# A change to a kernel

A Trainium2 kernel in Tile. Each change is traced through the code before it is run; then its result is given, and at the end why.

## The inputs

From the reference program:

~~~python
D_MODEL = 2048
BATCH = 1
SEQ = 256
DEPTH = 1
MIX_WIDTH = D_MODEL
DIFF_WIDTH = MIX_WIDTH // 2
MLA_WIDTH = MIX_WIDTH - DIFF_WIDTH
DIFF_HEAD_DIM = 64
DIFF_V_DIM = 2 * DIFF_HEAD_DIM
DIFF_HEADS = DIFF_WIDTH // DIFF_V_DIM
DIFF_ROT_DIM = DIFF_HEAD_DIM // 4
ROPE_THETA = 500000.0
LAMBDA_INIT_STD = 0.1
MLA_V_DIM = 128
MLA_HEADS = MLA_WIDTH // MLA_V_DIM
MLA_NOPE_DIM = 128
MLA_ROPE_DIM = 64
MLA_ROPE_THETA = 10000.0
Q_LORA_RANK = D_MODEL // 4
KV_LORA_RANK = D_MODEL // 8
D_FF = 4 * D_MODEL
Q_BLOCK = 128
NORM_EPS = 1e-6
N_MOD = 6
DIFF_Q_COLS = DIFF_HEADS * 2 * DIFF_HEAD_DIM
DIFF_K_COLS = DIFF_HEADS * 2 * DIFF_HEAD_DIM
DIFF_V_COLS = DIFF_HEADS * DIFF_V_DIM
IN_COLS = DIFF_Q_COLS + DIFF_K_COLS + DIFF_V_COLS + Q_LORA_RANK + KV_LORA_RANK + MLA_ROPE_DIM
kernel_name = "hybrid_diffattn_mla_sqrelu_adaln_encoder"
~~~

The reference program's inputs, by name, type and shape:

~~~text
x: float32 [1, 256, 2048]
c: float32 [1, 2048]
positions: int32 [1, 256]
w_ada: float32 [1, 2048, 12288]
b_ada: float32 [1, 12288]
g_norm_mix: float32 [1, 2048]
w_in: float32 [1, 2048, 3904]
lambda_q1: float32 [1, 64]
lambda_k1: float32 [1, 64]
lambda_q2: float32 [1, 64]
lambda_k2: float32 [1, 64]
g_diff_sub: float32 [1, 128]
g_q_a: float32 [1, 512]
w_q_b: float32 [1, 512, 1536]
g_kv_a: float32 [1, 256]
w_kv_b: float32 [1, 256, 2048]
w_out: float32 [1, 2048, 2048]
g_norm_ffn: float32 [1, 2048]
w_ff1: float32 [1, 2048, 8192]
w_ff2: float32 [1, 8192, 2048]
g_final: float32 [2048]
~~~

## The kernel

This version passes the check below. Parts that the changes do not touch are left out, as marked.

~~~python
from contextlib import ExitStack
import numpy as np
import concourse.bass as bass
import concourse.tile as tile
from concourse import mybir
from concourse.bass_isa import ReduceOp
from concourse.masks import make_identity
from concourse._compat import with_exitstack
F32 = mybir.dt.float32
F32R = mybir.dt.float32r
I32 = mybir.dt.int32
AF = mybir.ActivationFunctionType
ALU = mybir.AluOpType
AX = mybir.AxisListType
P = 128
D = 2048
S = 256
T = S // P
KT = D // P
H = 8
DH = 64
DV = 128
ROT = 16
RH = ROT // 2
QL = 512
KVL = 256
NOPE = 128
ROPE = 64
DFF = 8192
QK_COLS = 2 * H * DV
V_COLS = H * DV
LAT = QL + KVL + ROPE
IN_COLS = QK_COLS + V_COLS + LAT
EPS = 1e-6
LAMBDA_INIT = 0.8 - 0.6 * float(np.exp(-0.3 * 0))
GROUPS = ((0, 2), (2, 4), (6, 4), (10, 6))
ADA_AHEAD = 1.3
RAW_BUFS = 5
W_BUFS = 4
TWO_PI = 2.0 * np.pi
INV_2PI = float(np.float32(1.0 / TWO_PI))
RND = 12582912.0
PI_LO = float(np.nextafter(np.float32(np.pi), np.float32(0)))
HALF_PI_HI = float(np.float32(np.pi / 2))
HALF_PI_LO = float(np.float32(np.pi / 2 - HALF_PI_HI))
def _pieces():
    out, rest = [], TWO_PI
    for _ in range(3):
        m, e = np.frexp(rest)
        piece = float(np.ldexp(np.floor(m * 256.0) / 256.0, e))
        out.append(piece)
        rest -= piece
    out.append(float(np.float32(rest)))
    return out
PIECES = _pieces()
@with_exitstack
def encoder_layer(ctx: ExitStack, tc: tile.TileContext, x, c, positions, w_ada, b_ada, g_norm_mix, w_in,
                  lq1, lk1, lq2, lk2, g_diff_sub, g_q_a, w_q_b, g_kv_a, w_kv_b, w_out,
                  g_norm_ffn, w_ff1, w_ff2, g_final, consts, out):
    nc = tc.nc
    v, s, g, pe, sy = nc.vector, nc.scalar, nc.gpsimd, nc.tensor, nc.sync
    def kview(w):
        return w.rearrange("(kt p) n -> p kt n", p=P)
    w_ada_v, w_in_v, w_q_v, w_kv_v = kview(w_ada), kview(w_in), kview(w_q_b), kview(w_kv_b)
    w_out_v, w_ff1_v, w_ff2_v = kview(w_out), kview(w_ff1), kview(w_ff2)
    const = ctx.enter_context(tc.tile_pool(name="const", bufs=1))
    wp = ctx.enter_context(tc.tile_pool(name="wp", bufs=1))
    act = ctx.enter_context(tc.tile_pool(name="act", bufs=1))
    small = ctx.enter_context(tc.tile_pool(name="small", bufs=4))
    ps_stack = ctx.enter_context(ExitStack())
    psum = ps_stack.enter_context(tc.tile_pool(name="psum", bufs=4, space=bass.MemoryType.PSUM))
    cur = {"psum": psum, "mm": 4, "at": 4}
    def bank(name, tag="at"):
        return cur["psum"].tile([P, 512], F32, tag=tag, name=name, bufs=cur[tag])
    def raw_tile(shape, name):
        return wp.tile(shape, F32, tag="raw", name=name, bufs=RAW_BUFS)
    def split(shape, src, name):
        hi = wp.tile(shape, F32R, tag="hi", name=name + "_hi", bufs=W_BUFS)
        lo = wp.tile(shape, F32R, tag="lo", name=name + "_lo", bufs=W_BUFS)
        s.copy(hi, src)
        v.tensor_tensor(lo, src, hi.bitcast(F32), ALU.subtract)
        return hi, lo
    def rstd_of(ss, n, name, eps=EPS):
        w = ss.shape[-1]
        ms = small.tile([P, w], F32, tag=f"ms{w}", name=name + "_ms")
        v.tensor_scalar(ms, ss, 1.0 / n, eps, op0=ALU.mult, op1=ALU.add)
        r = small.tile([P, w], F32, tag=f"rs{w}", name=name + "_rs")
        g.tensor_tensor(r, ms, mhalf[:, 0:w], ALU.pow)
        return r
    def run(*streams):
        todo = [[0.0, i, w, it] for i, (w, it) in enumerate(streams)]
        while todo:
            todo.sort(key=lambda e: (e[0], e[1]))
            e = todo[0]
            try:
                e[0] += next(e[3]) / e[2]
            except StopIteration:
                todo.pop(0)
    def chain(*its):
        for it in its:
            yield from it
    ident = const.tile([P, P], F32, name="ident")
    make_identity(nc, ident)
    ones = const.tile([P, P], F32, name="ones")
    g.memset(ones, 1.0)
    mhalf = const.tile([P, 16], F32, name="mhalf")
    g.memset(mhalf, -0.5)
    def load_x(name):
        tiles = [act.tile([P, D], F32, tag=f"x{t}", name=f"{name}{t}") for t in range(T)]
        for t in range(T):
            sy.dma_start(tiles[t], x[t * P:(t + 1) * P, :])
        return tiles
    cols = const.tile([P, P], F32, name="cols")
    cs = const.tile([P, KT], F32, name="cs")
    bs1 = const.tile([P, KT], F32, name="bs1")
    gsub = const.tile([P, 1], F32, name="gsub")
    nlam = const.tile([P, 1], F32, name="nlam")
    NA = S + T * RH
    trig = const.tile([P, 2, NA], F32, name="trig")
    cosT, sinT = trig[:, 0, 0:S], trig[:, 1, 0:S]
    mf = const.tile([P, 2, KT], F32, name="mf")
    col = {}
    def ccol(nm, i=0, n=1):
        return cols[:, col[nm] + i:col[nm] + i + n]
    mix_stack = ctx.enter_context(ExitStack())
    proj_pool = mix_stack.enter_context(tc.tile_pool(name="proj", bufs=1))
    qk = [proj_pool.tile([P, QK_COLS], F32, tag=f"qk{t}", name=f"qk{t}") for t in range(T)]
    dv = [proj_pool.tile([P, V_COLS], F32, tag=f"dv{t}", name=f"dv{t}") for t in range(T)]
    lat = [proj_pool.tile([P, LAT], F32, tag=f"lat{t}", name=f"lat{t}") for t in range(T)]
    p1_stack = ctx.enter_context(ExitStack())
    p1 = p1_stack.enter_context(tc.tile_pool(name="p1", bufs=1))
    xt = load_x("x_in")
    stage = p1.tile([P, P], F32, name="stage")
    rows = 0
    for nm, src, n in (("c", c, 16), ("b_shift", b_ada[0:D], 16), ("b_scale", b_ada[D:2 * D], 16),
                       ("g_mix", g_norm_mix, 16), ("g_ffn", g_norm_ffn, 16),
                       ("g_q", g_q_a, 4), ("g_kv", g_kv_a, 2), ("g_sub", g_diff_sub, 1)):
        s.dma_start(stage[rows:rows + n, :], src.rearrange("(r p) -> r p", p=P))
        col[nm] = rows
        rows += n
    pst = bank("pst")
    pe.transpose(pst[:, 0:rows], stage[0:rows, :], ident[0:rows, 0:rows])
    v.tensor_copy(cols[:, 0:rows], pst[:, 0:rows])
    cexp = small.tile([P, KT], F32, tag="cexp", name="cexp", bufs=1)
    v.tensor_scalar(cexp, ccol("c", 0, 16), -1.0, 80.0, op0=ALU.mult, op1=ALU.min)
    s.activation(cexp, cexp, AF.Exp)
    v.tensor_scalar(cexp, cexp, 1.0, None, op0=ALU.add)
    v.reciprocal(cexp, cexp)
    v.tensor_tensor(cs, cexp, ccol("c", 0, 16), ALU.mult)
    cpad = p1.tile([P, KT, 32], F32, name="cpad")
    g.memset(cpad, 0.0)
    v.tensor_copy(cpad[:, :, 0], cs)
    v.tensor_scalar(bs1, ccol("b_scale", 0, 16), 1.0, None, op0=ALU.add)
    v.tensor_scalar(gsub, ccol("g_sub"), 1.0 - LAMBDA_INIT, None, op0=ALU.mult)
    def rotary_and_lambda():
        with tc.tile_pool(name="ang", bufs=1) as ap:
            cst = ap.tile([P, 16], F32, name="cst")
            s.dma_start(cst, consts)
            posi = ap.tile([P, S + T], I32, name="posi")
            s.dma_start(posi[:, 0:S], positions.partition_broadcast(P))
            s.dma_start(posi[:, S:S + T], positions.rearrange("(t p) -> p t", p=P))
            lamv = ap.tile([P, 4, DH], F32, name="lamv")
            for i, src in enumerate((lq1, lk1, lq2, lk2)):
                s.dma_start(lamv[:, i, :], src.partition_broadcast(P))
            lprod = ap.tile([P, 2, DH], F32, name="lprod")
            v.tensor_tensor(lprod[:, 0, :], lamv[:, 0, :], lamv[:, 1, :], ALU.mult)
            v.tensor_tensor(lprod[:, 1, :], lamv[:, 2, :], lamv[:, 3, :], ALU.mult)
            lsum = ap.tile([P, 2], F32, name="lsum")
# ... lines 169 to 172 left out
            posf = ap.tile([P, S + T], F32, name="posf")
            v.tensor_copy(posf, posi)
            ang = ap.tile([P, NA], F32, name="ang")
# ... lines 176 to 179 left out
            kk = ap.tile([P, NA], F32, name="kk")
# ... lines 181 to 190 left out
            v.tensor_scalar(trig[:, 1, 0:S], trig[:, 1, 0:S], cst[:, 1:2], None, op0=ALU.mult)
    def block(w_view, k0, nk, c0, w, lhs_hi, lhs_lo, name, evac, lk0=None):
        lk0 = k0 if lk0 is None else lk0
        nh = [(0, w // 2), (w // 2, w - w // 2)]
        ps = None
        for k in range(0, nk, 2):
            raw = raw_tile([P, 2, w], f"{name}_r{k}")
            sy.dma_start(raw, w_view[:, k0 + k:k0 + k + 2, c0:c0 + w])
            wt = [split([P, w], raw[:, i, :], f"{name}_w{k + i}") for i in range(2)]
            if ps is None:
                ps = [[bank(f"{name}_p{t}{j}", "mm") for j in range(2)] for t in range(T)]
            first, last = k == 0, k + 2 >= nk
            order = [(t, i) for t in range(T) for i in range(2)] if last else \
                [(t, i) for i in range(2) for t in range(T)]
            for t, i in order:
                hi, lo = wt[i]
                sl = slice(t * P, (t + 1) * P)
                for li, (lhs, rhs) in enumerate(((lhs_hi, hi), (lhs_hi, lo), (lhs_lo, hi))):
                    for j, (n0, nw) in enumerate(nh):
                        pe.matmul(ps[t][j][:, 0:nw], lhsT=lhs[(lk0 + k + i) // 8][:, (lk0 + k + i) % 8, sl], rhs=rhs[:, n0:n0 + nw],
                                  start=(first and i == 0 and li == 0), stop=(last and i == 1 and li == 2))
            if last:
                for t in range(T):
                    for j, (n0, nw) in enumerate(nh):
                        evac(t, j, n0, nw, ps[t][j][:, 0:nw])
            yield 5.2 * w / 1024
    def ada_cols(which, k0, nk, name, hold):
        w = nk * P
        pg = bank(name + "_pg", "at")
# ... lines 220 to 229 left out
        ev = small.tile([P, 512], F32, tag="tmp", name=name + "_ev", bufs=2)
        s.copy(ev[:, 0:w], pg[:, 0:w])
        hold.append(ev)
    def ada_group(gi):
        k0, nk = GROUPS[gi]
        while nk > 0:
            n = min(nk, 4)
            yield from ada_part(k0, n)
            k0, nk = k0 + n, nk - n
    def ada_part(k0, nk):
        hold = []
# ... lines 241 to 248 left out
        md = small.tile([P, 16], F32, tag="md", name=f"md{gi}", bufs=2)
# ... lines 250 to 256 left out
        for i in range(0, nk, 2):
            hf, k = divmod(k0 + i, 8)
            sl = slice(k, k + 2)
            s.copy(hT_hi[hf][:, sl, :], xnT[hf][:, sl, :])
            v.tensor_tensor(hT_lo[hf][:, sl, :], xnT[hf][:, sl, :], hT_hi[hf][:, sl, :].bitcast(F32), ALU.subtract)
    def ada_acc(which, half, name, done):
        acc = act.tile([P, 1024], F32, tag="adah", name=f"{name}{half}", bufs=1)
        c0 = which * D + half * 1024
        g.memset(acc, 0.0)
        sy.dma_start(acc[0:1, :], b_ada[c0:c0 + 1024].unsqueeze(0))
        for k in range(0, KT, 2):
            raw = raw_tile([P, 2, 1024], f"{name}{half}_r{k}")
            sy.dma_start(raw, w_ada_v[:, k:k + 2, c0:c0 + 1024])
            for i in range(2):
                v.scalar_tensor_tensor(acc, raw[:, i, :], cs[:, k + i:k + i + 1], acc, op0=ALU.mult, op1=ALU.add)
            yield 1.0
        done(acc, half)
    def ada_gate(which, gate, name):
        def done(acc, half):
            for j in range(2):
                g.partition_all_reduce(gate[:, half * 1024 + j * 512:half * 1024 + (j + 1) * 512],
                                       acc[:, j * 512:(j + 1) * 512], P, ReduceOp.add)
        for half in range(2):
            yield from ada_acc(which, half, name, done)
    def ada_ffn(which, row, name):
        def done(acc, half):
            pcf = bank(f"{name}{half}_pc")
            for k in range(8):
                pe.matmul(pcf[:, k:k + 1], lhsT=acc[:, k * P:(k + 1) * P], rhs=ones[:, 0:1], start=True, stop=True)
            dst = mf[:, row, half * 8:half * 8 + 8]
            if row == 0:
                v.tensor_scalar(dst, pcf[:, 0:8], 1.0, None, op0=ALU.add)
                v.tensor_tensor(dst, dst, ccol("g_ffn", half * 8, 8), ALU.mult)
            else:
                v.tensor_copy(dst, pcf[:, 0:8])
        for half in range(2):
            yield from ada_acc(which, half, name, done)
    def pair(name, halves, dt=F32R):
        return [[act.tile([P, 8, S], dt, tag=f"h{hf}{part}", name=f"{name}{hf}{part}") for hf in halves]
                for part in range(2)]
    hT_hi, hT_lo = pair("hT", (0, 1))
    xnT = [act.tile([P, 8, S], F32, tag=f"n{hf}", name=f"xnT{hf}") for hf in range(2)]
    for t in range(T):
        ss = small.tile([P, 1], F32, tag="ss", name=f"ss{t}")
        s.activation(qk[t], xt[t], AF.Square, accum_out=ss)
        r = rstd_of(ss, D, f"mix{t}")
        v.tensor_scalar(qk[t], xt[t], r, None, op0=ALU.mult)
    for kp in range(0, KT, 2):
# ... lines 305 to 308 left out
        v.tensor_copy(xnT[kp // 8][:, kp % 8:kp % 8 + 2, :], pt.rearrange("p (k q) -> p k q", k=2))
    def in_block(gi, part):
        k0, nk = GROUPS[gi]
        c0, w, dst, d0 = ((QK_COLS + V_COLS, LAT, lat, 0), (2048, 1024, dv, 0), (0, 1024, qk, 0),
                          (1024, 1024, qk, 1024))[part]
        def evac(t, j, n0, nw, ps):
            dd = dst[t][:, d0 + n0:d0 + n0 + nw]
            if gi == 0:
                s.copy(dd, ps)
            else:
                v.tensor_tensor(dd, ps, dd, ALU.add)
        return block(w_in_v, k0, nk, c0, w, hT_hi, hT_lo, f"in{gi}_{c0}", evac)
    NG = len(GROUPS)
    run((1.0, ada_group(0)))
    rotary_and_lambda()
    for gi in range(NG - 1):
        k0, nk = GROUPS[gi]
        na = 2 * GROUPS[gi + 1][1]
        run((10.3 * nk, chain(*[in_block(gi, p_) for p_ in range(4)])), (na * ADA_AHEAD, ada_group(gi + 1)))
    p1_stack.close()
    at_stack = mix_stack
    at = at_stack.enter_context(tc.tile_pool(name="at", bufs=1))
    nq = QL // P
    nkv = KVL // P
    cq_hi, cq_lo = (act.tile([P, nq + nkv, S], F32R, tag=f"n{i}", name=f"cq{i}") for i in range(2))
    mla_f = act.tile([P, D], F32, tag="x0", name="mla_f")
    mla_r = act.tile([P, D], F32R, tag="x1", name="mla_r")
    kn = mla_f[:, 0:1024].rearrange("p (h q) -> p h q", h=4)
    vm = mla_f[:, 1024:2048].rearrange("p (t h e) -> p t h e", t=T, h=4)
    rw = mla_r.rearrange("p (x y k a b c) -> p x y k a b c", x=2, y=2, k=nq, a=2, b=2)
    krz = at.tile([P, 2, S], F32, name="krz")
    def rope_T(pt, name):
        t1 = small.tile([P, S], F32, tag="r1", name=name + "_r1", bufs=2)
        t2 = small.tile([P, S], F32, tag="r2", name=name + "_r2", bufs=2)
        v.tensor_tensor(t1, pt[:, 0:S], cosT, ALU.mult)
        v.tensor_tensor(t2, pt[:, S:2 * S], sinT, ALU.mult)
        return t1, t2
    def latent_prep():
        g.memset(krz, 0.0)
        kpd = []
        for t in range(T):
            for nm, o, n in (("q", 0, QL), ("kv", QL, KVL)):
                junk = small.tile([P, QL], F32, tag="tmp", name=f"junk{nm}{t}", bufs=2)
                ss = small.tile([P, 1], F32, tag="ss", name=f"ss{nm}{t}")
                s.activation(junk[:, 0:n], lat[t][:, o:o + n], AF.Square, accum_out=ss)
                r = rstd_of(ss, n, f"l{nm}{t}")
                v.tensor_scalar(lat[t][:, o:o + n], lat[t][:, o:o + n], r, None, op0=ALU.mult)
            kp_ = lat[t][:, QL + KVL:LAT]
            kd = at.tile([P, 4, DH], F32, tag="qr", name=f"kpd{t}", bufs=3)
            g.tensor_copy(kd[:, 0:2, :], kp_.unsqueeze(1).broadcast_to((P, 2, DH)))
            g.tensor_copy(kd[:, 2:4, 0:32], kp_[:, 32:64].unsqueeze(1).broadcast_to((P, 2, 32)))
            g.tensor_copy(kd[:, 2:4, 32:64], kp_[:, 0:32].unsqueeze(1).broadcast_to((P, 2, 32)))
            kpd.append(kd)
        for kp in range(0, nq + nkv, 2):
            pt = bank(f"lT{kp}")
            for i in range(2):
                for t in range(T):
                    pe.transpose(pt[:, i * S + t * P:i * S + (t + 1) * P], lat[t][:, (kp + i) * P:(kp + i + 1) * P],
                                 ident)
            for i in range(2):
                k = kp + i
                gc = ccol("g_q", k) if k < nq else ccol("g_kv", k - nq)
                s.activation(cq_hi[:, k, :], pt[:, i * S:(i + 1) * S], AF.Copy, scale=gc)
                v.scalar_tensor_tensor(cq_lo[:, k, :], pt[:, i * S:(i + 1) * S], gc, cq_hi[:, k, :].bitcast(F32),
                                       op0=ALU.mult, op1=ALU.subtract)
            yield 0.5
        pt = bank("krT")
        for o in range(2):
            for t in range(T):
                pe.transpose(pt[:, o * S + t * P:o * S + (t + 1) * P],
                             kpd[t][:, 2 * o:2 * o + 2, :].rearrange("p a b -> p (a b)"), ident)
        t1, t2 = rope_T(pt, "kr")
        v.tensor_tensor(krz[0:64, 0, :], t1[0:64, :], t2[0:64, :], ALU.add)
        v.tensor_tensor(krz[64:128, 1, :], t1[64:128, :], t2[64:128, :], ALU.add)
        yield 0.5
    def three(ps, pairs):
        m = len(pairs) * 3
        i = 0
        for (ah, al), (bh, bl) in pairs:
            for a_, b_ in ((ah, bh), (ah, bl), (al, bh)):
                pe.matmul(ps, lhsT=a_, rhs=b_, start=(i == 0), stop=(i == m - 1))
                i += 1
    def latent_kv(cg):
        raw = raw_tile([P, nkv, 1024], f"kv_r{cg}")
        sy.dma_start(raw, w_kv_v[:, :, cg * 1024:(cg + 1) * 1024])
        kvs = [split([P, 4, 256], raw[:, i, :].rearrange("p (h e) -> p h e", h=4), f"kv{cg}_{i}")
               for i in range(nkv)]
        for pr in range(2):
            pk = bank(f"pk{cg}{pr}")
            for i in range(2):
                hh = 2 * pr + i
                three(pk[:, i * S:(i + 1) * S],
                      [((kvs[k][0][:, hh, 0:P], kvs[k][1][:, hh, 0:P]), (cq_hi[:, nq + k, :], cq_lo[:, nq + k, :]))
                       for k in range(nkv)])
            s.copy(kn[:, 2 * pr:2 * pr + 2, :], pk.rearrange("p (h q) -> p h q", h=2))
            yield 1.3
        for t in range(T):
            pv = bank(f"pv{cg}{t}")
            tl = slice(t * P, (t + 1) * P)
            three(pv, [((cq_hi[:, nq + k, tl], cq_lo[:, nq + k, tl]),
                        (kvs[k][0][:, :, P:2 * P], kvs[k][1][:, :, P:2 * P])) for k in range(nkv)])
            s.copy(vm[:, t, :, :], pv.rearrange("p (h e) -> p h e", h=4))
            yield 1.3
    def latent_q(hp, hold):
        raw = raw_tile([P, nq, 384], f"q_r{hp}")
        sy.dma_start(raw, w_q_v[:, :, hp * 384:(hp + 1) * 384])
        qs = [split([P, 2, 2, 192], raw[:, 2 * i:2 * i + 2, :].rearrange("p k (h e) -> p k h e", h=2),
                    f"q{hp}_{i}") for i in range(2)]
        for part in range(2):
            for i in range(2):
                src = qs[i][part].bitcast(F32)
                for k in range(2):
                    s.copy(rw[:, part, 0, 2 * i + k].rearrange("p a b c -> p a (b c)"), src[:, k, :, NOPE:192])
                    for hf in range(2):
                        s.copy(rw[:, part, 1, 2 * i + k, :, 1 - hf, :],
                               src[:, k, :, NOPE + 32 * hf:NOPE + 32 * hf + 32])
        qn = at.tile([P, 2, S], F32, tag="qn", name=f"qn{hp}", bufs=2)
        pq = bank(f"pq{hp}")
        for i in range(2):
            three(pq[:, i * S:(i + 1) * S],
                  [((qs[k // 2][0][:, k % 2, i, 0:P], qs[k // 2][1][:, k % 2, i, 0:P]), (cq_hi[:, k, :], cq_lo[:, k, :]))
                   for k in range(nq)])
            yield 1.3
        s.copy(qn, pq.rearrange("p (h q) -> p h q", h=2))
        pr_ = bank(f"pr{hp}")
        for o in range(2):
            three(pr_[:, o * S:(o + 1) * S],
                  [((rw[:, 0, o, k].rearrange("p a b c -> p (a b c)"), rw[:, 1, o, k].rearrange("p a b c -> p (a b c)")),
                    (cq_hi[:, k, :], cq_lo[:, k, :])) for k in range(nq)])
            yield 1.3
        qr = at.tile([P, S], F32, tag="qr", name=f"qr{hp}", bufs=3)
        t1, t2 = rope_T(pr_, f"qr{hp}")
        v.tensor_tensor(qr, t1, t2, ALU.add)
        hold.append((qn, qr))
    def softmax_rows(sc, scale, p, sums, name):
        nm = small.tile([P, 2], F32, tag="nm", name=name + "_nm")
        v.tensor_reduce(nm, sc, AX.X, ALU.max, negate=True)
        v.tensor_scalar(nm, nm, scale, None, op0=ALU.mult)
        for i in range(2):
            s.activation(p[:, i, :], sc[:, i, :], AF.Exp, bias=nm[:, i:i + 1], scale=scale,
                         accum_out=sums[:, i:i + 1])
        v.reciprocal(sums, sums)
    def latent_head(h, qn, qr):
        i, hh = h % 2, h % 4
        sc = bank(f"ms{h}")
        for t in range(T):
            pe.matmul(sc[:, t * S:(t + 1) * S], lhsT=qn[:, i, t * P:(t + 1) * P], rhs=kn[:, hh, :],
                      start=True, stop=False)
            pe.matmul(sc[:, t * S:(t + 1) * S], lhsT=qr[:, t * P:(t + 1) * P], rhs=krz[:, i, :],
                      start=False, stop=True)
        yield 1.8
        p = p_buf()
        sums = small.tile([P, 2], F32, tag="sums", name=f"msum{h}")
        softmax_rows(sc.rearrange("p (t k) -> p t k", t=2), float((NOPE + ROPE) ** -0.5), p, sums, f"m{h}")
        for t in range(T):
            v.tensor_scalar(p[:, t, :], p[:, t, :], sums[:, t:t + 1], None, op0=ALU.mult)
        tp = bank(f"mtp{h}")
        for kt in range(T):
            for t in range(T):
                pe.transpose(tp[:, kt * S + t * P:kt * S + (t + 1) * P], p[:, t, kt * P:(kt + 1) * P], ident)
        pT = pT_buf()
        s.copy(pT, tp.rearrange("p (k q) -> p k q", k=2))
        yield 0.6
        po = bank(f"mo{h}")
        for kt in range(T):
            pe.matmul(po[:, 0:S], lhsT=vm[:, kt, hh, :], rhs=pT[:, kt, :], start=(kt == 0), stop=(kt == T - 1))
        s.copy(om_hi[0][:, h, :], po[:, 0:S])
        v.tensor_tensor(om_lo[0][:, h, :], po[:, 0:S], om_hi[0][:, h, :].bitcast(F32), ALU.subtract)
        yield 0.9
    def latent():
        for hp in range(H // 2):
            if hp % 2 == 0:
                yield from latent_kv(hp // 2)
            hold = []
            yield from latent_q(hp, hold)
            for i in range(2):
                yield from latent_head(2 * hp + i, *hold[0])
    def diff_rope():
        for t in range(T):
            gv = qk[t].rearrange("p (g e) -> p g e", e=DH)
            ng = 2 * 2 * H
            x1, x2 = gv[:, :, 0:RH], gv[:, :, RH:ROT]
            cb = trig[:, 0, S + t * RH:S + (t + 1) * RH].unsqueeze(1).broadcast_to((P, ng, RH))
            sb = trig[:, 1, S + t * RH:S + (t + 1) * RH].unsqueeze(1).broadcast_to((P, ng, RH))
            t1 = small.tile([P, ng, RH], F32, tag="r1", name=f"d1{t}", bufs=2)
            t2 = small.tile([P, ng, RH], F32, tag="r2", name=f"d2{t}", bufs=2)
            v.tensor_tensor(t1, x1, sb, ALU.mult)
            v.tensor_tensor(t2, x2, sb, ALU.mult)
            v.tensor_tensor(x1, x1, cb, ALU.mult)
            v.tensor_tensor(x2, x2, cb, ALU.mult)
            v.tensor_tensor(x1, x1, t2, ALU.subtract)
            v.tensor_tensor(x2, x2, t1, ALU.add)
            yield 0.1
    def diff_head(h):
        pt = bank(f"dT{h}")
        for o in range(2):
            for t in range(T):
                pe.transpose(pt[:, o * S + t * P:o * S + (t + 1) * P],
                             qk[t][:, o * 1024 + h * P:o * 1024 + (h + 1) * P], ident)
        qT = at.tile([P, S], F32, tag="qr", name=f"dqT{h}", bufs=3)
        s.copy(qT, pt[:, 0:S])
        z = kz[h % 2]
        s.copy(z[0:64, 0, :], pt[0:64, S:2 * S])
        v.tensor_copy(z[64:128, 1, :], pt[64:128, S:2 * S])
        yield 0.5
        tp = bank(f"dtp{h}")
        pT = pT_buf()
        for t in range(T):
            sc = bank(f"ds{h}{t}")
            pe.matmul(sc, lhsT=qT[:, t * P:(t + 1) * P], rhs=z.rearrange("p a b -> p (a b)"), start=True, stop=True)
            yield 0.9
            p = p_buf()
            sums = small.tile([P, 2], F32, tag="sums", name=f"dsum{h}{t}")
            softmax_rows(sc.rearrange("p (t k) -> p t k", t=2), float(DH ** -0.5), p, sums, f"d{h}{t}")
            v.tensor_tensor(sums[:, 1:2], sums[:, 1:2], nlam, ALU.mult)
            s.mul(p[:, 0, :], p[:, 0, :], sums[:, 0:1])
            v.scalar_tensor_tensor(p[:, 0, :], p[:, 1, :], sums[:, 1:2], p[:, 0, :], op0=ALU.mult, op1=ALU.add)
            for kt in range(T):
                pe.transpose(tp[:, kt * S + t * P:kt * S + (t + 1) * P], p[:, 0, kt * P:(kt + 1) * P], ident)
            yield 0.2
        s.copy(pT, tp.rearrange("p (k q) -> p k q", k=2))
        po = bank(f"do{h}")
        for t in range(T):
            for kt in range(T):
                pe.matmul(po[:, t * P:(t + 1) * P], lhsT=pT[:, kt, t * P:(t + 1) * P],
                          rhs=dv[kt][:, h * P:(h + 1) * P], start=(kt == 0), stop=(kt == T - 1))
        for t in range(T):
            v.tensor_scalar(qk[t][:, h * P:(h + 1) * P], po[:, t * P:(t + 1) * P], 2.0 ** -32, 2.0 ** 60,
                            op0=ALU.mult, op1=ALU.min)
        yield 0.9
    def diff_norm():
        for t in range(T):
            o_ = qk[t][:, 0:1024]
            sq = qk[t][:, 1024:2048]
            o3 = o_.rearrange("p (h e) -> p h e", e=P)
            v.tensor_scalar(o_, o_, -(2.0 ** 60), None, op0=ALU.max)
            s.activation(sq, o_, AF.Square)
            ss = small.tile([P, H], F32, tag="ss8", name=f"dss{t}")
            v.tensor_reduce(ss, sq.rearrange("p (h e) -> p h e", e=P), AX.X, ALU.add)
            r = rstd_of(ss, DV, f"dr{t}", eps=EPS * 2.0 ** -64)
            fin = small.tile([P, H], F32, tag="fin8", name=f"fin{t}")
            v.tensor_scalar(fin, ss, 2.0 ** 64, None, op0=ALU.is_lt)
            v.tensor_tensor(r, r, fin, ALU.mult)
            v.tensor_tensor(o3, o3, r.unsqueeze(2).broadcast_to((P, H, P)), ALU.mult)
            yield 0.1
        for hp in range(H // 2):
            pt = bank(f"oT{hp}")
            for i in range(2):
                for t in range(T):
                    h = 2 * hp + i
                    pe.transpose(pt[:, i * S + t * P:i * S + (t + 1) * P], qk[t][:, h * P:(h + 1) * P], ident)
            p3 = pt.rearrange("p (h q) -> p h q", h=2)
            hs = slice(2 * hp, 2 * hp + 2)
            s.activation(od_hi[0][:, hs, :], p3, AF.Copy, scale=gsub)
            v.scalar_tensor_tensor(od_lo[0][:, hs, :], p3, gsub, od_hi[0][:, hs, :].bitcast(F32),
                                   op0=ALU.mult, op1=ALU.subtract)
            yield 0.5
    def mixer_out(k0, lhs, name):
        def evac_for(n0):
            def evac(t, j, o, w, ps):
                sl = slice(n0 + o, n0 + o + w)
                tmp = small.tile([P, 512], F32, tag="tmp", name=f"{name}t{n0}{t}{j}", bufs=2)
                v.tensor_tensor(tmp, ps, gate_m[:, sl], ALU.mult)
                (g if k0 else v).tensor_tensor(xt[t][:, sl], xt[t][:, sl], tmp, ALU.add)
            return evac
        for n0 in (0, 1024):
            yield from block(w_out_v, k0, H, n0, 1024, *lhs, f"{name}{n0}", evac_for(n0), lk0=0)
    gate_m = act.tile([P, D], F32, tag="gate", name="gate_m")
    ada_m = chain(ada_gate(2, gate_m, "gate_m"), ada_ffn(4, 0, "scale_f"), ada_ffn(3, 1, "shift_f"))
    def take(it, n):
        for _ in range(n):
            r = next(it, None)
            if r is None:
                return
            yield r
    gl = NG - 1
    run((1.0, in_block(gl, 0)))
    run((1.0, latent_prep()), (4.0, in_block(gl, 1)))
    om_hi, om_lo = pair("om", (0,))
    lat_gen = latent()
    run((20.0, chain(in_block(gl, 2), in_block(gl, 3))), (10.0, take(lat_gen, 8)), (8.0, take(ada_m, 8)))
    asc = [act.tile([P, D], F32, tag=f"h1{i}", name=f"asc{i}") for i in range(2)]
    p_ring = [asc[0][:, i * 512:(i + 1) * 512].rearrange("p (a q) -> p a q", a=2) for i in range(4)]
    pT_ring = [asc[1][:, i * 512:(i + 1) * 512].rearrange("p (a q) -> p a q", a=2) for i in range(2)]
    kz = [asc[1][:, 1024 + i * 512:1024 + (i + 1) * 512].rearrange("p (a q) -> p a q", a=2) for i in range(2)]
    cnt = {"p": 0, "pT": 0}
    def p_buf():
        cnt["p"] += 1
        return p_ring[cnt["p"] % 4]
    def pT_buf():
        cnt["pT"] += 1
        return pT_ring[cnt["pT"] % 2]
    for z in kz:
        g.memset(z, 0.0)
    run((64.0, lat_gen), (52.0, chain(diff_rope(), *[diff_head(h) for h in range(H)])), (16.0, take(ada_m, 16)))
    xt = load_x("x_res")
    run((42.0, mixer_out(H, (om_hi, om_lo), "outm")), (12.0, take(ada_m, 12)))
    od_hi, od_lo = pair("od", (1,))
    run((1.0, diff_norm()))
    run((42.0, mixer_out(0, (od_hi, od_lo), "outd")), (12.0, ada_m))
    mix_stack.close()
    h2_hi, h2_lo = pair("h2", (0, 1))
    ff = ctx.enter_context(tc.tile_pool(name="ff", bufs=1))
    acc = [ff.tile([P, D], F32, name=f"acc{t}") for t in range(T)]
    for t in range(T):
        ss = small.tile([P, 1], F32, tag="ss", name=f"ssf{t}")
        s.activation(acc[t], xt[t], AF.Square, accum_out=ss)
        r = rstd_of(ss, D, f"ffn{t}")
        v.tensor_scalar(acc[t], xt[t], r, None, op0=ALU.mult)
    for k in range(KT):
        pt = bank(f"h2T{k}")
        for t in range(T):
            pe.transpose(pt[:, t * P:(t + 1) * P], acc[t][:, k * P:(k + 1) * P], ident)
        tmp = small.tile([P, S], F32, tag="r1", name=f"h2t{k}", bufs=2)
# ... lines 623 to 626 left out
    cur["psum"] = ctx.enter_context(tc.tile_pool(name="psum2", bufs=2, space=bass.MemoryType.PSUM))
    cur["mm"], cur["at"] = 6, 2
    FC = 1024
    NCH = DFF // FC
    gate_f = act.tile([P, D], F32, tag="gate", name="gate_f")
    gfin = ff.tile([P, D], F32, name="gfin")
    ada_f = ada_gate(5, gate_f, "gate_f")
    def ff1(ci, hold):
        rl = ff.tile([P, T, FC], F32, tag="rl", name=f"rl{ci}", bufs=1)
        def evac(t, j, o, w, ps):
            s.activation(rl[:, t, o:o + w], ps, AF.Relu)
            v.tensor_tensor(rl[:, t, o:o + w], rl[:, t, o:o + w], rl[:, t, o:o + w], ALU.mult)
        yield from block(w_ff1_v, 0, KT, ci * FC, FC, h2_hi, h2_lo, f"f1_{ci}", evac)
        hold.append(rl)
    def ff_T(ci, rl):
        f_hi = act.tile([P, FC // P, S], F32R, tag="n0", name=f"fh{ci}")
        f_lo = act.tile([P, FC // P, S], F32R, tag="n1", name=f"fl{ci}")
        for kp in range(0, FC // P, 2):
            pt = bank(f"fT{ci}_{kp}")
            for i in range(2):
                for t in range(T):
                    pe.transpose(pt[:, i * S + t * P:i * S + (t + 1) * P], rl[:, t, (kp + i) * P:(kp + i + 1) * P], ident)
            p3 = pt.rearrange("p (k q) -> p k q", k=2)
            s.copy(f_hi[:, kp:kp + 2, :], p3)
            v.tensor_tensor(f_lo[:, kp:kp + 2, :], p3, f_hi[:, kp:kp + 2, :].bitcast(F32), ALU.subtract)
        return [f_hi], [f_lo]
    def ff2(ci, f_hi, f_lo, last):
        nks = FC // P
        def evac_for(n0):
            def evac(t, j, o, w, ps):
                sl = slice(n0 + o, n0 + o + w)
                if ci == 0:
                    s.copy(acc[t][:, sl], ps)
                elif not last:
                    v.tensor_tensor(acc[t][:, sl], ps, acc[t][:, sl], ALU.add)
                else:
                    v.tensor_tensor(acc[t][:, sl], ps, gate_f[:, sl], ALU.mult)
                    v.tensor_tensor(xt[t][:, sl], xt[t][:, sl], acc[t][:, sl], ALU.add)
            return evac
# ... lines 666 to 669 left out
        hold = []
# ... lines 671 to 683 left out
    for t in range(T):
        ss = small.tile([P, 1], F32, tag="ss", name=f"sso{t}")
        s.activation(acc[t], xt[t], AF.Square, accum_out=ss)
        r = rstd_of(ss, D, f"fin{t}")
        v.scalar_tensor_tensor(acc[t], xt[t], r, gfin, op0=ALU.mult, op1=ALU.mult)
        sy.dma_start(out[t * P:(t + 1) * P, :], acc[t])
_INS = ["x", "c", "positions", "w_ada", "b_ada", "g_norm_mix", "w_in", "lambda_q1", "lambda_k1", "lambda_q2",
        "lambda_k2", "g_diff_sub", "g_q_a", "w_q_b", "g_kv_a", "w_kv_b", "w_out", "g_norm_ffn", "w_ff1", "w_ff2",
        "g_final"]
def _consts():
    def inv(dim, theta):
        e = (np.arange(0, dim, 2).astype(np.float32) / np.float32(dim)).astype(np.float32)
        return (np.float32(1.0) / np.power(np.float32(theta), e).astype(np.float32)).astype(np.float32)
    t = np.zeros((P, 16), np.float32)
    t[:, 0] = np.tile(inv(ROPE, 10000.0), P // (ROPE // 2))
    t[:, 1] = np.where(np.arange(P) % ROPE < ROPE // 2, -1.0, 1.0)
    t[:, 2:2 + RH] = inv(ROT, 500000.0)[None, :]
    return t
def kernel(**inputs):
# ... lines 703 to 713 left out
    for name in _INS + ["consts"]:
        a = arrays[name]
        args.append(nc.dram_tensor(name, a.shape, mybir.dt.from_np(a.dtype), kind="ExternalInput").ap())
    args.append(nc.dram_tensor("out", (S, D), F32, kind="ExternalOutput").ap())
# ... lines 718 to 722 left out
~~~

## The check

Each version is built for the chip and then run in the instruction-level simulator with its race detector on. The run must end, and the outputs must be finite and agree with the reference within bounds. A version can fail by a data race, a semaphore race, a deadlock, NaN or inf, wrong values, a read of memory that it has not written, or a refusal by the build. The simulator fills memory that was never written with NaN and refuses most reads of bytes that still belong to an earlier tile. Tile gives a tile its slot at its first write; tiles of one tag take their slots in the order in which the code first writes them, while other ready work may be reordered; a deadlock over slots is found when the kernel is built.

## Change 1, to the kernel above

~~~diff
--- before.py
+++ after.py
@@ -333,8 +333,8 @@
     cq_hi, cq_lo = (act.tile([P, nq + nkv, S], F32R, tag=f"n{i}", name=f"cq{i}") for i in range(2))
     mla_f = act.tile([P, D], F32, tag="x0", name="mla_f")
     mla_r = act.tile([P, D], F32R, tag="x1", name="mla_r")
-    kn = mla_f[:, 0:1024].rearrange("p (h q) -> p h q", h=4)
-    vm = mla_f[:, 1024:2048].rearrange("p (t h e) -> p t h e", t=T, h=4)
+    kn = [mla_f[:, i * 512:(i + 1) * 512].rearrange("p (h q) -> p h q", h=2) for i in range(2)]
+    vm = [mla_f[:, 1024 + i * 512:1024 + (i + 1) * 512].rearrange("p (t h e) -> p t h e", t=T, h=2) for i in range(2)]
     rw = mla_r.rearrange("p (x y k a b c) -> p x y k a b c", x=2, y=2, k=nq, a=2, b=2)
     krz = at.tile([P, 2, S], F32, name="krz")
     def rope_T(pt, name):
@@ -354,7 +354,7 @@
                 r = rstd_of(ss, n, f"l{nm}{t}")
                 v.tensor_scalar(lat[t][:, o:o + n], lat[t][:, o:o + n], r, None, op0=ALU.mult)
             kp_ = lat[t][:, QL + KVL:LAT]
-            kd = at.tile([P, 4, DH], F32, tag="qr", name=f"kpd{t}", bufs=3)
+            kd = at.tile([P, 4, DH], F32, tag="dqT", name=f"kpd{t}", bufs=2)
             g.tensor_copy(kd[:, 0:2, :], kp_.unsqueeze(1).broadcast_to((P, 2, DH)))
             g.tensor_copy(kd[:, 2:4, 0:32], kp_[:, 32:64].unsqueeze(1).broadcast_to((P, 2, 32)))
             g.tensor_copy(kd[:, 2:4, 32:64], kp_[:, 0:32].unsqueeze(1).broadcast_to((P, 2, 32)))
@@ -388,27 +388,24 @@
             for a_, b_ in ((ah, bh), (ah, bl), (al, bh)):
                 pe.matmul(ps, lhsT=a_, rhs=b_, start=(i == 0), stop=(i == m - 1))
                 i += 1
-    def latent_kv(cg):
-        raw = raw_tile([P, nkv, 1024], f"kv_r{cg}")
-        sy.dma_start(raw, w_kv_v[:, :, cg * 1024:(cg + 1) * 1024])
-        kvs = [split([P, 4, 256], raw[:, i, :].rearrange("p (h e) -> p h e", h=4), f"kv{cg}_{i}")
-               for i in range(nkv)]
-        for pr in range(2):
-            pk = bank(f"pk{cg}{pr}")
-            for i in range(2):
-                hh = 2 * pr + i
-                three(pk[:, i * S:(i + 1) * S],
-                      [((kvs[k][0][:, hh, 0:P], kvs[k][1][:, hh, 0:P]), (cq_hi[:, nq + k, :], cq_lo[:, nq + k, :]))
-                       for k in range(nkv)])
-            s.copy(kn[:, 2 * pr:2 * pr + 2, :], pk.rearrange("p (h q) -> p h q", h=2))
-            yield 1.3
-        for t in range(T):
-            pv = bank(f"pv{cg}{t}")
+    def latent_kv(hp):
+        raw = raw_tile([P, nkv, 512], f"kv_r{hp}")
+        sy.dma_start(raw, w_kv_v[:, :, hp * 512:(hp + 1) * 512])
+        hi, lo = split([P, nkv, 2, 256], raw.rearrange("p k (h e) -> p k h e", h=2), f"kv{hp}")
+        pk = bank(f"pk{hp}")
+        for i in range(2):
+            three(pk[:, i * S:(i + 1) * S],
+                  [((hi[:, k, i, 0:P], lo[:, k, i, 0:P]), (cq_hi[:, nq + k, :], cq_lo[:, nq + k, :]))
+                   for k in range(nkv)])
+        s.copy(kn[hp % 2], pk.rearrange("p (h q) -> p h q", h=2))
+        yield 1.3
+        pv = bank(f"pv{hp}")
+        for t in range(T):
             tl = slice(t * P, (t + 1) * P)
-            three(pv, [((cq_hi[:, nq + k, tl], cq_lo[:, nq + k, tl]),
-                        (kvs[k][0][:, :, P:2 * P], kvs[k][1][:, :, P:2 * P])) for k in range(nkv)])
-            s.copy(vm[:, t, :, :], pv.rearrange("p (h e) -> p h e", h=4))
-            yield 1.3
+            three(pv[:, t * S:(t + 1) * S], [((cq_hi[:, nq + k, tl], cq_lo[:, nq + k, tl]),
+                                              (hi[:, k, :, P:2 * P], lo[:, k, :, P:2 * P])) for k in range(nkv)])
+        s.copy(vm[hp % 2], pv.rearrange("p (t h e) -> p t h e", t=T, h=2))
+        yield 1.3
     def latent_q(hp, hold):
         raw = raw_tile([P, nq, 384], f"q_r{hp}")
         sy.dma_start(raw, w_q_v[:, :, hp * 384:(hp + 1) * 384])
@@ -436,7 +433,7 @@
                   [((rw[:, 0, o, k].rearrange("p a b c -> p (a b c)"), rw[:, 1, o, k].rearrange("p a b c -> p (a b c)")),
                     (cq_hi[:, k, :], cq_lo[:, k, :])) for k in range(nq)])
             yield 1.3
-        qr = at.tile([P, S], F32, tag="qr", name=f"qr{hp}", bufs=3)
+        qr = at.tile([P, S], F32, tag="qr", name=f"qr{hp}", bufs=2)
         t1, t2 = rope_T(pr_, f"qr{hp}")
         v.tensor_tensor(qr, t1, t2, ALU.add)
         hold.append((qn, qr))
@@ -448,41 +445,33 @@
             s.activation(p[:, i, :], sc[:, i, :], AF.Exp, bias=nm[:, i:i + 1], scale=scale,
                          accum_out=sums[:, i:i + 1])
         v.reciprocal(sums, sums)
-    def latent_head(h, qn, qr):
-        i, hh = h % 2, h % 4
-        sc = bank(f"ms{h}")
-        for t in range(T):
-            pe.matmul(sc[:, t * S:(t + 1) * S], lhsT=qn[:, i, t * P:(t + 1) * P], rhs=kn[:, hh, :],
-                      start=True, stop=False)
+    def latent_scores(h, qn, qr):
+        i = h % 2
+        kh = kn[h // 2 % 2][:, i, :]
+        sc = bank(f"ms{h}", "mm")
+        for t in range(T):
+            pe.matmul(sc[:, t * S:(t + 1) * S], lhsT=qn[:, i, t * P:(t + 1) * P], rhs=kh, start=True, stop=False)
             pe.matmul(sc[:, t * S:(t + 1) * S], lhsT=qr[:, t * P:(t + 1) * P], rhs=krz[:, i, :],
                       start=False, stop=True)
-        yield 1.8
         p = p_buf()
         sums = small.tile([P, 2], F32, tag="sums", name=f"msum{h}")
         softmax_rows(sc.rearrange("p (t k) -> p t k", t=2), float((NOPE + ROPE) ** -0.5), p, sums, f"m{h}")
         for t in range(T):
             v.tensor_scalar(p[:, t, :], p[:, t, :], sums[:, t:t + 1], None, op0=ALU.mult)
+        return p
+    def latent_values(h, p):
         tp = bank(f"mtp{h}")
         for kt in range(T):
             for t in range(T):
                 pe.transpose(tp[:, kt * S + t * P:kt * S + (t + 1) * P], p[:, t, kt * P:(kt + 1) * P], ident)
         pT = pT_buf()
         s.copy(pT, tp.rearrange("p (k q) -> p k q", k=2))
-        yield 0.6
         po = bank(f"mo{h}")
         for kt in range(T):
-            pe.matmul(po[:, 0:S], lhsT=vm[:, kt, hh, :], rhs=pT[:, kt, :], start=(kt == 0), stop=(kt == T - 1))
+            pe.matmul(po[:, 0:S], lhsT=vm[h // 2 % 2][:, kt, h % 2, :], rhs=pT[:, kt, :],
+                      start=(kt == 0), stop=(kt == T - 1))
         s.copy(om_hi[0][:, h, :], po[:, 0:S])
         v.tensor_tensor(om_lo[0][:, h, :], po[:, 0:S], om_hi[0][:, h, :].bitcast(F32), ALU.subtract)
-        yield 0.9
-    def latent():
-        for hp in range(H // 2):
-            if hp % 2 == 0:
-                yield from latent_kv(hp // 2)
-            hold = []
-            yield from latent_q(hp, hold)
-            for i in range(2):
-                yield from latent_head(2 * hp + i, *hold[0])
     def diff_rope():
         for t in range(T):
             gv = qk[t].rearrange("p (g e) -> p g e", e=DH)
@@ -499,33 +488,37 @@
             v.tensor_tensor(x1, x1, t2, ALU.subtract)
             v.tensor_tensor(x2, x2, t1, ALU.add)
             yield 0.1
-    def diff_head(h):
+    def diff_heads_T(h):
         pt = bank(f"dT{h}")
         for o in range(2):
             for t in range(T):
                 pe.transpose(pt[:, o * S + t * P:o * S + (t + 1) * P],
                              qk[t][:, o * 1024 + h * P:o * 1024 + (h + 1) * P], ident)
-        qT = at.tile([P, S], F32, tag="qr", name=f"dqT{h}", bufs=3)
+        qT = at.tile([P, S], F32, tag="dqT", name=f"dqT{h}", bufs=2)
         s.copy(qT, pt[:, 0:S])
         z = kz[h % 2]
         s.copy(z[0:64, 0, :], pt[0:64, S:2 * S])
         v.tensor_copy(z[64:128, 1, :], pt[64:128, S:2 * S])
-        yield 0.5
-        tp = bank(f"dtp{h}")
-        pT = pT_buf()
-        for t in range(T):
-            sc = bank(f"ds{h}{t}")
+        return qT, z
+    def diff_scores(h, qT, z):
+        ps = []
+        for t in range(T):
+            sc = bank(f"ds{h}{t}", "mm")
             pe.matmul(sc, lhsT=qT[:, t * P:(t + 1) * P], rhs=z.rearrange("p a b -> p (a b)"), start=True, stop=True)
-            yield 0.9
             p = p_buf()
             sums = small.tile([P, 2], F32, tag="sums", name=f"dsum{h}{t}")
             softmax_rows(sc.rearrange("p (t k) -> p t k", t=2), float(DH ** -0.5), p, sums, f"d{h}{t}")
             v.tensor_tensor(sums[:, 1:2], sums[:, 1:2], nlam, ALU.mult)
             s.mul(p[:, 0, :], p[:, 0, :], sums[:, 0:1])
             v.scalar_tensor_tensor(p[:, 0, :], p[:, 1, :], sums[:, 1:2], p[:, 0, :], op0=ALU.mult, op1=ALU.add)
+            ps.append(p)
+        return ps
+    def diff_values(h, ps):
+        tp = bank(f"dtp{h}")
+        pT = pT_buf()
+        for t in range(T):
             for kt in range(T):
-                pe.transpose(tp[:, kt * S + t * P:kt * S + (t + 1) * P], p[:, 0, kt * P:(kt + 1) * P], ident)
-            yield 0.2
+                pe.transpose(tp[:, kt * S + t * P:kt * S + (t + 1) * P], ps[t][:, 0, kt * P:(kt + 1) * P], ident)
         s.copy(pT, tp.rearrange("p (k q) -> p k q", k=2))
         po = bank(f"do{h}")
         for t in range(T):
@@ -535,7 +528,6 @@
         for t in range(T):
             v.tensor_scalar(qk[t][:, h * P:(h + 1) * P], po[:, t * P:(t + 1) * P], 2.0 ** -32, 2.0 ** 60,
                             op0=ALU.mult, op1=ALU.min)
-        yield 0.9
     def diff_norm():
         for t in range(T):
             o_ = qk[t][:, 0:1024]
@@ -585,8 +577,9 @@
     run((1.0, in_block(gl, 0)))
     run((1.0, latent_prep()), (4.0, in_block(gl, 1)))
     om_hi, om_lo = pair("om", (0,))
-    lat_gen = latent()
-    run((20.0, chain(in_block(gl, 2), in_block(gl, 3))), (10.0, take(lat_gen, 8)), (8.0, take(ada_m, 8)))
+    hold = []
+    run((20.0, chain(in_block(gl, 2), in_block(gl, 3))), (8.0, chain(latent_kv(0), latent_q(0, hold))),
+        (8.0, take(ada_m, 8)))
     asc = [act.tile([P, D], F32, tag=f"h1{i}", name=f"asc{i}") for i in range(2)]
     p_ring = [asc[0][:, i * 512:(i + 1) * 512].rearrange("p (a q) -> p a q", a=2) for i in range(4)]
     pT_ring = [asc[1][:, i * 512:(i + 1) * 512].rearrange("p (a q) -> p a q", a=2) for i in range(2)]
@@ -600,7 +593,26 @@
         return pT_ring[cnt["pT"] % 2]
     for z in kz:
         g.memset(z, 0.0)
-    run((64.0, lat_gen), (52.0, chain(diff_rope(), *[diff_head(h) for h in range(H)])), (16.0, take(ada_m, 16)))
+    def attention():
+        lp = dp = None
+        for i in range(H + 1):
+            if i < H:
+                if i % 2 == 0 and i > 0:
+                    yield from latent_kv(i // 2)
+                    yield from latent_q(i // 2, hold)
+                lp_n = latent_scores(i, *hold[i // 2])
+                yield 1.8
+                dp_n = diff_scores(i, *diff_heads_T(i))
+                yield 2.0
+            if i > 0:
+                latent_values(i - 1, lp)
+                yield 1.5
+                diff_values(i - 1, dp)
+                yield 1.5
+            if i < H:
+                lp, dp = lp_n, dp_n
+    run((1.0, diff_rope()))
+    run((100.0, attention()), (30.0, take(ada_m, 28)))
     xt = load_x("x_res")
     run((42.0, mixer_out(H, (om_hi, om_lo), "outm")), (12.0, take(ada_m, 12)))
     od_hi, od_lo = pair("od", (1,))
~~~

### Trace

1. The hunks, in order.
- `kn`, `vm`: each becomes a list of two 512-column views of `mla_f`, one per parity of the head pair.
- `kd`: tag `qr` (3 slots) becomes tag `dqT` (2 slots).
- `latent_kv(hp)`: one head pair, raw `[P, 2, 512]`, a single `split`, one `pk` bank and one `pv` bank.
- `qr`: bufs 3 becomes 2.
- `latent_head` becomes `latent_scores` (`mm` bank, one `p_buf()`) and `latent_values` (`at` banks, one `pT_buf()`); `latent()` is removed.
- `diff_head` becomes `diff_heads_T`, `diff_scores` (two `mm` banks, two `p_buf()`) and `diff_values`.
- The run calls: `hold` is a shared list, and kv/q of pair 0 run beside `in_block`.
- `attention()`: scores of head i are written before values of head i-1; `take(ada_m, 28)` replaces 16.

2. `kn`/`vm` regions. `kn[0]` is columns 0..511, `kn[1]` 512..1023, `vm[0]` 1024..1535, `vm[1]` 1536..2047. `[P, 512]` viewed as (h=2, q=256) and (t=2, h=2, e=128) both hold 512 elements. Does a later pair overwrite values still to be read? Pair 1 is written at i=2 into index 1, while `latent_values(1, lp)` later in that trip reads `vm[1 // 2 % 2]` = `vm[0]`. At i=4 pair 2 writes `vm[0]`, and `latent_values(3, ...)` reads `vm[3 // 2 % 2]` = `vm[1]`. At i=6 pair 3 writes `vm[1]`; head 5 reads `vm[0]`. `kn` is read only in `latent_scores`, after its own pair's write. The two-deep views suffice here.

3. `latent_kv` shapes. `w_kv_v[:, :, hp * 512:(hp + 1) * 512]` covers 4 × 512 = 2048 columns, two heads of 256 each. `split` on `[P, 2, 2, 256]` is 1024 floats, the same size as the old `hi` tile. Key matmul: lhsT `hi[:, k, i, 0:P]` is 128 by 128, rhs 256 wide, output half a bank. Value matmul: rhs `hi[:, k, :, P:2 * P]` is 2 × 128 = 256, output `pv[:, t * S:(t + 1) * S]`. Two groups share a bank, each opened with `start`. Can the second clear a partial sum? Group t=0 issues all six matmuls before t=1 begins, and the Trainium skill's PSUM page says the clear touches bits, not data. The copy reads (t, h, e), matching the write order.

4. Slots in the third run. `latent_q` holds two `hi` tiles over its yields, and a `block` trip takes two more and uses them up before its yield: 4 against `W_BUFS = 4`. `latent_kv` has traced all uses of its own before `latent_q` starts. Its one tile plus two is 3. For `at` banks, `pk` and `pv` are copied out before a yield, and `pq` alone spans one. `block` uses four `mm` banks, and no scores run beside it there. No slot cycle appears.

5. Tags `qr` and `dqT`. kpd0 and kpd1 take the two `dqT` slots and are read by the `krT` transposes before any `dqT0` write. dqT2 needs dqT0 free; its readers are the matmuls of `diff_scores(0)`, earlier in code. qr2, written at i=4, needs qr0 free; its last reader is `latent_scores(1)`. `qn` has the same pattern. The growth is 1 KiB per partition (3 slots to 4); the total cannot be formed from the printed parts.

6. `kz`. `diff_heads_T(h)` writes `kz[h % 2]`, and `diff_scores(h)` reads it immediately. The off-diagonal halves stay zero from `g.memset(z, 0.0)`. `qk` columns: `diff_values(i-1)` writes columns (i-1)*128 onward of the query half, whose query was transposed at trip i-1. Later heads read other columns. `diff_rope()` is run alone and precedes all transposes.

7. The p ring. `p_ring` is still four views of `asc[0]`: `for i in range(4)`, returned by `cnt["p"] += 1` and `return p_ring[cnt["p"] % 4]`. These are views of one tile, so a new call gives no new slot; a write simply replaces the content in program order. How many calls lie between a write of p and its read?
- i=0: `latent_scores(0)` count 1, slot 1. `diff_scores(0)` counts 2 and 3, slots 2 and 3. No values. `lp` = slot 1, `dp` = [slot 2, slot 3].
- i=1: `latent_scores(1)` count 4, slot 0. `diff_scores(1)` counts 5 and 6, slots 1 and 2. Only then `latent_values(0, lp)` transposes slot 1, and `diff_values(0, dp)` transposes slots 2 and 3.

Slot 1 now holds head 1's differential weights for t=0, not head 0's latent softmax. Slot 2 holds head 1's differential weights for t=1, where head 0's for t=0 are wanted. Slot 3 is intact.

8. Middle and last trips. In general head i has counts 3i+1, 3i+2, 3i+3, and the next trip writes 3i+4, 3i+5, 3i+6. Modulo 4, 3i+5 equals 3i+1 and 3i+6 equals 3i+2. At i=4, head 3 has counts 10, 11, 12 (slots 2, 3, 0), and head 4 writes 13, 14, 15 (slots 1, 2, 3): slots 2 and 3 are lost. At i=8 no scores are written, so head 7 alone is right. Heads 0 to 6 lose all of the latent p and the first query half of the differential p.

9. Does the dependency tracking turn this into something else? Each overwrite precedes the read in code, so the read is ordered after the newer write; the result is deterministic, with no unordered pair. The bytes belong to the same live tile `asc[0]`, so no read of foreign or unwritten bytes arises. The content is finite: `p[:, 0, :]` carries combined normalised weights, and the latent read of `p[:, t, :]` with t=1 takes the unnormalised exponentials in `p[:, 1, :]`, at most 1 after the maximum is subtracted.

10. Effect on the output. For heads 0 to 6, `po` of the latent branch is built from another branch's weights, and `diff_norm` normalises a wrong vector to unit size. Both go through `w_out` and the gate into the residual. Seven of eight heads in both mixers are affected, far beyond rounding.

11. `pT_ring`: `latent_values` and `diff_values` alternate over two slots, each written and read within the function. PSUM in attention: `mm` banks are each read by the softmax in the same function, and `tp`/`po` are used at once from four `at` banks.

12. `ada_m` counts: 8 + 28 + 12 = 48 yields, which is 3 × 2 × 8. The final `done` runs when the last `run` resumes `ada_m`, before `mix_stack.close()`. `gate_m` is complete after yield 16, before `mixer_out` reads it.

13. Weighing. No build refusal, slot cycle or race follows from the printed lines. The one fault is certain on every schedule: a four-deep ring for p, where the new order needs five or six live buffers. The run is expected to finish with finite, wrong outputs.

Verdict before the run: it gives wrong values (chance of passing: 3 in 100).

### Result

The version produced NaN or inf.

~~~text
NonfiniteError: dt.float32@x_res0_3162_set:[[2048, 128], [1, 2048]]_acted has 262123 nonfinite elements, 99.99198913574219%
~~~

## Trying a fix

Steps 7 and 8 find the fault. Latent `p[:, 0, :]` receives `nlam`-scaled weights, and unclamped `om` likely carries enormous values through `mixer_out` into `x_res0`, at which the message counts 262123 of 128 × 2048 elements nonfinite once `_acted`. Six live buffers are needed; `lat`, idle after `latent_prep`, supplies two without growth.

~~~diff
--- before.py
+++ after.py
@@ -582,5 +582,6 @@
         (8.0, take(ada_m, 8)))
     asc = [act.tile([P, D], F32, tag=f"h1{i}", name=f"asc{i}") for i in range(2)]
-    p_ring = [asc[0][:, i * 512:(i + 1) * 512].rearrange("p (a q) -> p a q", a=2) for i in range(4)]
+    p_ring = [asc[0][:, i * 512:(i + 1) * 512].rearrange("p (a q) -> p a q", a=2) for i in range(4)] + \
+        [lat[t][:, 0:512].rearrange("p (a q) -> p a q", a=2) for t in range(T)]
     pT_ring = [asc[1][:, i * 512:(i + 1) * 512].rearrange("p (a q) -> p a q", a=2) for i in range(2)]
     kz = [asc[1][:, 1024 + i * 512:1024 + (i + 1) * 512].rearrange("p (a q) -> p a q", a=2) for i in range(2)]
@@ -588,5 +589,5 @@
     def p_buf():
         cnt["p"] += 1
-        return p_ring[cnt["p"] % 4]
+        return p_ring[cnt["p"] % 6]
     def pT_buf():
         cnt["pT"] += 1
~~~

Head i takes counts 3i+1 to 3i+3 and head i+1 the next three, so six views are distinct modulo 6, and the following head writes only after the values were read. Both `lat` tiles are 832 columns wide, their pool stays open until `mix_stack.close()`, and they are last read in `latent_prep`. No space is added. The remaining risk is that the magnitude argument rests on left-out inputs, so another source of nonfinite values could remain. Chance of passing: 87 in 100.

The patched version passed the check.

The pass confirms that six buffers remove the nonfinite values; the size of `nlam` and the overflow stay a guess at left-out lines and inputs, and the patched version was not run on a chip. The patch cures the fault: no two heads' live buffers coincide, and the new order is kept whole. It gives up only the idle state of 512 columns in each `lat` tile. `pT_ring` needs no mending, since each function writes and reads its buffer itself.

## Why change 1 failed

A view of a live tile gets no new slot: Tile keeps conflicting accesses to it in program order, so a read sees the newest earlier write, and a rotation must be as deep as the buffers live at once. Before the change, `latent_head` and `diff_head` wrote each p and transposed it with no `yield` in between, so one buffer was live. By the code, a chip would be harmed too: the overwrite is in program order.

The trace in hindsight. Steps 7 and 8 found the overwrite with the right slots. Step 9 went wrong: "The content is finite: `p[:, 0, :]` carries combined normalised weights". It bounded only `p[:, 1, :]`, by 1, and assumed the combined half was equally tame. That half contains `v.tensor_tensor(sums[:, 1:2], sums[:, 1:2], nlam, ALU.mult)`, so its size follows `nlam`, not a softmax.

The printed guards gave the warning: `2.0 ** -32, 2.0 ** 60` in `diff_values`, then `-(2.0 ** 60)` and the `ALU.is_lt` mask in `diff_norm`, protect the differential path against enormous results. `latent_values` has none. Asking what an unguarded reader does with guarded data would have put overflow beside wrong values. Step 10 names `diff_norm` for the differential side but does not ask what large weights do on the latent side, which has no such step. Step 13 repeats the error of step 9 when it expects "finite, wrong outputs".

Step 13 says "five or six live buffers"; the count is six, three per head for two heads. Step 4 says that "`pq` alone spans one" yield; in `latent_q` both `pq` and `pr_` are held over two yields each, one after the other, which does no harm with four `at` banks.

To carry over. When a reordering puts the next head's writes before the previous head's reads, count the live ring buffers. If one is overwritten, check whether the wrong reader has the guards that the data's own consumer has before forecasting finite values.
